# A change to a kernel

A Trainium2 kernel in raw Bass. Each change is traced through the code before it is run; then its result is given, and at the end why.

## The inputs

From the reference program:

~~~python
D_MODEL = 1024
BATCH = 1
SEQ = 512
DEPTH = 1
MOBA_HEADS = 8
MOBA_HEAD_DIM = 64
MOBA_BLOCK = 256
MOBA_TOPK = 3
MOBA_Q_CHUNK = 16
MOBA_WIDTH = MOBA_HEADS * MOBA_HEAD_DIM
DIFF_HEADS = 4
DIFF_HEAD_DIM = 64
DIFF_Q_BLOCK = 128
DIFF_WIDTH = DIFF_HEADS * 2 * DIFF_HEAD_DIM
N_BRANCHES = 2
IN_COLS = 3 * MOBA_WIDTH + 3 * DIFF_WIDTH + N_BRANCHES * D_MODEL
D_FF = -(-8 * D_MODEL // (3 * 256)) * 256
NORM_EPS = 1e-6
SUBLN_EPS = 1e-5
ALIBI_MAX_BIAS = 8.0
NEG = -1e30
GLA_HEADS = 4
GLA_DK = 64
GLA_DV = 128
GLA_GATE_RANK = 16
GLA_GATE_TAU = 16.0
GLA_CHUNK = 64
GLA_QK = GLA_HEADS * GLA_DK
GLA_V = GLA_HEADS * GLA_DV
ATTN_HEADS = 8
ATTN_HEAD_DIM = 64
ATTN_DIM = ATTN_HEADS * ATTN_HEAD_DIM
DILATED_PAIRS = ((128, 1), (512, 4), (2048, 16))
ATTN_BLOCK = 128
MIX_WIDTH = GLA_V + ATTN_DIM
IN_SPLITS = (GLA_QK, GLA_QK, GLA_V, GLA_V, GLA_GATE_RANK, ATTN_DIM, ATTN_DIM, ATTN_DIM)
IN_WIDTH = sum(IN_SPLITS)
D_FF_2 = 2816
CONV_WIDTH = 3
N_MOD = 6
EPS = 1e-6
def setup_inputs(seed=0):
    out = dict(first_inputs(seed))
    for name, value in second_inputs(seed + 1).items():
        if name != "x":
            out[name + "_2"] = value
    return out
def setup_inputs(seed=0):
    import zlib
    import numpy as np
    out = dict(_drawn_inputs(seed))
    spreads = {}
    factors = {'lam_q1': 29.962,
     'b_ada_2': 3.995,
     'norm1_g_2': 8.0,
     'gla_w_gate_2': 2.951,
     'gla_b_gate_2': 40.913,
     'gla_norm_g_2': 8.0,
     'q_norm_g_2': 8.0,
     'k_norm_g_2': 8.0,
     'norm2_g_2': 8.0,
     'conv_b_2': 8.0}
    for name, (base, spread) in spreads.items():
        noise = np.random.default_rng([zlib.crc32(name.encode()), seed]).standard_normal(out[name].shape)
        drawn = base * np.exp(spread * noise) if base else spread * noise
        out[name] = __import__('jax').numpy.asarray(drawn.astype(out[name].dtype))
    for name, factor in factors.items():
        out[name] = (out[name] * factor).astype(out[name].dtype)
    return out
~~~

## The kernel

This version passes the check below. Parts that the changes do not touch are left out, as marked.

~~~python
from contextlib import ExitStack, contextmanager
import numpy as np
import concourse.bass as bass
from concourse import mybir
F32 = mybir.dt.float32
F32R = mybir.dt.float32r
I32 = mybir.dt.int32
ACT = mybir.ActivationFunctionType
ALU = mybir.AluOpType
P = 128
S = 512
NT = S // P
# ... lines 13 to 19 left out
ROWOFF = [0, 128, 384, 768]
# ... lines 21 to 29 left out
    n = 12
    s = 2.0 ** (-8.0 * np.arange(1, n + 1) / n)
    diff = np.arange(4) * 3 + 2
    moba = np.setdiff1d(np.arange(n), diff)
    return s[moba], s[diff]
def slopes_table():
    moba, diff = slopes_first()
    dil = [2.0 ** (-(h + 1)) for h in range(8)]
    return [float(v) for v in moba] + [float(v) for v in np.repeat(diff, 2)] + dil
VEC_COLS = [("norm_mix_pre_g", 8), ("norm_mix_post_g", 8), ("norm_ffn_pre_g", 8), ("norm_ffn_post_g", 8),
            ("norm1_g_2", 8), ("norm2_g_2", 8), ("b_ada_2", 48), ("gla_b_gate_2", 2), ("diff_subln_g", 1),
            ("gla_norm_g_2", 1), ("conv_b_2", 44), ("conv_w_2", 132), ("q_norm_g_2", 1), ("k_norm_g_2", 1)]
VEC_AT = {}
VECS = 0
for _name, _cols in VEC_COLS:
    VEC_AT[_name] = VECS
    VECS += _cols
PHASES = [("mixing", 16, 16, 16), ("w_out", 3, 3, 2), ("ffn", NF, NF - 1, 1), ("down", 8, 8, 8),
          ("gla", 4, 5, 4), ("dilated", 4, 4, 4), ("w_out_2", 3, 3, 2), ("ffn_2", NF, NF - 1, 1), ("down_2", 8, 8, 8)]
UNITS_BEFORE = {name: [sum(p[1 + s] for p in PHASES[:n]) for s in range(SLOTS)]
                for n, (name, *_) in enumerate(PHASES)}
ROUNDS = [(10, "qkgg", 0), (14, "qkgg", 4), (18, "qkgg", 8), (22, "qkgg", 12),
          (26, "qkgga", 16), (31, "qkgga", 22), (36, "qkgg", 28), (40, "ggaa", 32)]
BRANCH_B = (44, 38)
# ... lines 54 to 62 stand in the diff
def turned_other(i, n):
    return 3 * (i if i < 4 else i - 4) + n
def output_of(i, t, half=0):
    _, kinds, u = ROUNDS[i]
    return u + sum(2 if kind == "a" else 1 for kind in kinds[:t]) + half
THIRDS = ((0, 0, 0, 4, 0, 2, 1, 1, 1, 1, 1, 1, 1, 1, 0, 0), (0, 0, 0, 2, 2, 1, 1, 2, 1, 0, 0, 1, 0, 0, 0, 0))
SECOND_SUM_AT = (4, 5)
DOWN = (1, 0, 2)
def gla_slot(n):
    return -n % SLOTS
class Waits:
    def __init__(self, eng):
        self.eng, self.n, self.loop = eng, {}, None
    def next(self, signal, ahead=0, times=1):
        unit, credit = signals[signal.name]
        key = (signal.name, ahead)
        self.n[key] = self.n.get(key, 0) + times
        value = self.n[key] - ahead + credit
        if self.loop is None:
            assert value > 0, f"below 1: {key}"
            return value * unit
        i, per, start = self.loop
        assert key in per, f"not in the loop: {key}"
        assert start[key] + times - ahead + credit > 0, f"starts below 1: {key}"
        return i * (per[key] * unit) + value * unit
    def skip(self, signal, times, ahead=0):
        key = (signal.name, ahead)
        self.n[key] = self.n.get(key, 0) + times
# ... lines 91 to 94 left out
    def repeat(self, times, counts):
        per = {((k[0].name, k[1]) if isinstance(k, tuple) else (k.name, 0)): v for k, v in counts.items()}
        start = {k: self.n.get(k, 0) for k in per}
        with self.eng.Fori(0, times) as i:
# ... lines 99 to 104 left out
        for k in per:
            self.n[k] = start[k] + per[k] * times
signals = {}
def build(nc, a, out):
    with ExitStack() as ctx:
# ... lines 110 to 212 left out
        bank = [ctx.enter_context(nc.psum_tensor(f"bank{i}", [P, S], F32)) for i in range(8)]
        G0, G1, S0, S1, T0, T1, O0, O1 = bank
        G, SB_, TB, OB = (G0, G1), (S0, S1), (T0, T1), (O0, O1)
# ... lines 216 to 221 left out
        sc_ready, sc_read = signal("sc_ready"), signal("sc_read")
# ... lines 223 to 225 left out
        turned0, turned1 = signal("turned0"), signal("turned1")
        o_done = signal("o_done")
        o_sq, o_ms, o_rs, o_normed = signal("o_sq"), signal("o_ms"), signal("o_rs"), signal("o_normed")
# ... lines 229 to 303 left out
        gy_f32, gy_hi, gy_ready = signal("gy_f32"), signal("gy_hi"), signal("gy_ready", credit=1)
        stored = signal("stored", 16)
        TOKENS = (slice(0, S // 2), slice(S // 2, S))
# ... lines 307 to 312 left out
            return hbuf[:, i % 4 // 2, TOKENS[i % 2]]
        def mod_shift(n, k):
            return modc[:, 24 * n + k:24 * n + k + 1]
        def col(name, k=0):
            return cols[:, bass.ds(k + VEC_AT[name], 1)]
        def tile_done(eng, n):
            eng.wait_ge(unit_done[n % SLOTS], n // SLOTS + 2)
        def output_done(eng, u):
            n, half = OUTPUTS[u]
            if half:
                tile_done(eng, n)
            else:
                eng.wait_ge(half_done, HALVED.index(n) + 1)
        def dilated_bank(p, s):
            return O0 if (p, s) == (0, 2) else G[(3 * p + s) % 2]
        def wait_dilated_bank(eng, p, s):
            p, s = divmod(3 * p + s - 2, 3)
            eng.wait_ge((q_staged, k_staged, v_staged)[s], p + 1)
        LATE_BANKS = (T1, S0, S1, G0, G1, T0)
        def output_bank(u):
            return G[u % 2] if u < 34 else LATE_BANKS[(u - 34) % 6]
        def w_out_bank(t):
            return (G0, G1, O1, T0, T1)[t % 5]
        def w_out_half(b, t, h):
# ... lines 337 to 344 stand in the diff
            if i == 7:
                return gate_last[:, t, :]
            return gate_b[:, gate_of(i, t), :] if i < 4 else gate_a[:, gate_of(i, t) % 2, :]
        def branch_output(c):
            i, t = ((4, 4), (5, 4), (7, 2), (7, 3))[c // 2]
            return output_of(i, t, c % 2)
        block = ctx.enter_context(nc.Block())
        @block.gpsimd
        def _(pool):
            w = Waits(pool)
            step = signal("pool_step")
            def then(ins):
                ins.then_inc(step, 1)
                pool.wait_ge(step, w.next(step))
            pool.memset(ones[:, :], 1.0).then_inc(ones_ready, 1)
            pool.wait_ge(ones_ready, w.next(ones_ready))
            then(pool.memset(ident[:, :], 0.0))
            then(pool.affine_select(out=ident[:, :], in_=ident[:, :], compare_op=ALU.not_equal, fill=1.0,
                                    base=0, pattern=[[-1, P]], channel_multiplier=1))
            for t, v in ((blk, 0.0), (eps6, NORM_EPS), (eps5, SUBLN_EPS)):
                then(pool.memset(t[:, :], v))
            then(pool.memset(blk[0:64, 0:64], 1.0))
            then(pool.memset(blk[64:128, 64:128], 1.0))
            pool.drain().then_inc(const_ready, 1)
            def differences(to):
                for r in range(NT):
                    n = P * (r + 1)
                    then(pool.iota(to[:, ROWOFF[r]:ROWOFF[r] + n], pattern=[[-1, n]], base=r * P,
# ... lines 373 to 455 left out
        def _(pe):
# ... lines 457 to 491 left out
            def sum_of_second_half():
                w.skip(sq_g[0], 4)
                w.skip(sq_used[1], 4)
                pe.wait_ge(sq_used[0], w.next(sq_used[0], times=4))
                pe.matmul(S1[:, TOKENS[1]], ones[:, :], sqacc[:, TOKENS[1]], start=True, stop=False)
                pe.wait_ge(sq_g[1], w.next(sq_g[1], times=4))
# ... lines 498 to 535 left out
            def sum_squares():
                w.skip(sq_g[0], 4)
                w.skip(sq_used[1], 4)
                pe.wait_ge(sq_used[0], w.next(sq_used[0], times=4))
                pe.matmul(S0[:, :], ones[:, :], sqacc[:, :], start=True, stop=False)
                pe.wait_ge(sq_g[1], w.next(sq_g[1], times=4))
# ... lines 542 to 598 left out
            for n in range(3):
                value_products(n, (S0, S1, O0, O1))
# ... lines 601 to 603 left out
            value_products(3, (S0, S1, O0, O1))
# ... lines 605 to 609 left out
            unit(O1, 0, h_hi, h_lo)
            pe.wait_ge(v_diff_ready, NT)
            def output_bank_free(u):
                if u in (35, 36):
                    pe.wait_ge(sc_read, 64)
                elif u == 39:
                    pe.wait_ge(turned0, 24)
                elif u in (37, 38):
                    pe.wait_ge(g_free[(u + 1) % 2], 17)
                elif u >= 40:
                    pe.wait_ge(g_free[u % 2], u // 2 - 2)
                elif 2 <= u < 34:
                    pe.wait_ge(g_free[u % 2], u // 2)
            def step(i, n):
                first, kinds, _ = ROUNDS[i]
                t, k = divmod(n, KU)
                slot = (first + t) % SLOTS
                if k == 0:
                    pe.wait_ge(split_ready[slot], w.next(split_ready[slot]))
                half = k // 4 if kinds[t] == "a" else 0
                length = 4 if kinds[t] == "a" else KU
                u = output_of(i, t, half)
                kr = k % length
                if kr == 0:
                    output_bank_free(u)
                hi, lo = (y_hi, y_lo) if kinds[t] == "a" else (h_hi, h_lo)
                for m, (wt, act_) in enumerate(((w_hi, hi), (w_hi, lo), (w_lo, hi))):
                    last = pe.matmul(output_bank(u)[:, :], wt[:, slot, k, :], act_[:, kr, :],
                                     start=(kr == 0 and m == 0), stop=(kr == length - 1 and m == 2))
                if k == KU - 1:
                    last.then_inc(unit_done[slot], 1)
                elif kr == length - 1:
                    last.then_inc(half_done, 1)
# ... lines 643 to 666 stand in the diff
                    pe.wait_ge(turned1, turned_other(i, n)) if i or n else None
                for m in range(maps):
                    at_ = 0
                    for r in rows:
                        for j in range(r + 1):
                            last = pe.transpose(TB[m][:, at_:at_ + P], probs_[:, m, ROWOFF[r] + P * j:ROWOFF[r] + P * j + P],
                                                ident[:, :])
                            at_ += P
                last.then_inc(w_turned, 1)
            def pair_values(i):
                pe.wait_ge(turned0, 3 * i + 3)
                if i >= 1:
                    pe.wait_ge(yb_ready, i)
                if two_maps(i):
                    pe.wait_ge(turned1, turned_other(i, 3))
                    pe.wait_ge(vd_ready, i - 7) if i >= 8 else None
                    for j in range(NT):
                        for m in range(2):
                            h = slice(64 * m, 64 * m + 64)
                            v, turned = ((v_moba[:, j, P * i + 64 * m:P * i + 64 * m + 64], pT_moba) if i < 4 else
                                         (v_dil[:, i % 2, j, h], pT_dil))
                            last = pe.matmul(O0[h, P * j:S], v, turned[:, m, j, P * j:S], start=(j == 0), stop=(j == NT - 1))
                else:
                    for j in range(NT):
                        last = pe.matmul(O0[:, P * j:S], v_diff[:, j, P * (i - 4):P * (i - 3)], pT_diff[:, j, P * j:S],
                                         start=(j == 0), stop=(j == NT - 1))
                last.then_inc(o_done, 1)
# ... lines 694 to 723 stand in the diff
                if i < 7:
                    fill(i, turn2, steps)
                else:
                    fill(i, turn2, 22)
                    pair_values(7)
                    fill(i, 22, 25)
                    pair_squares(7)
                    fill(i, 25, steps)
            def branch_row(n, half, k):
                slot = n % SLOTS
                u = OUTPUTS.index((n, half))
                if k == 0:
                    output_bank_free(u)
                for m, (wt, act_) in enumerate(((w_hi, y_hi), (w_hi, y_lo), (w_lo, y_hi))):
                    last = pe.matmul(output_bank(u)[:, :], wt[:, slot, 4 * half + k, :], act_[:, 4 + k, :],
                                     start=(k == 0 and m == 0), stop=(k == 3 and m == 2))
                if k == 3:
                    last.then_inc(unit_done[slot] if half else half_done, 1)
            for n in range(44, 48):
                pe.wait_ge(split_ready[n % SLOTS], w.next(split_ready[n % SLOTS]))
                late = 3 if n == 44 else 4
                for half in range(2):
                    for k in range(late):
                        branch_row(n, half, k)
# ... lines 748 to 767 left out
            def ffn(read0, read1, squares):
# ... lines 769 to 774 left out
                if squares:
                    three_units_by_halves(0, (T0, O0, O1))
# ... lines 777 to 785 left out
                else:
                    pe.wait_ge(drained_x[1], 5 // 2 + 2)
                    three_units_by_halves(1, (T0, S0, O1))
                    gate()
                with w.repeat(NF - (3 if squares else 2), {**{split_ready[s]: 1 for s in range(2)}, (read0, 1): 1, (read1, 1): 1}):
                    up()
                    gate()
            def down(read):
                pe.wait_ge(f_ready, w.next(f_ready, times=NF - 1))
# ... lines 795 to 813 left out
            for t in range(2):
                last = pe.matmul(TB[t][:, :], wgate[0:16, P * t:P * t + P], glr[0:16, :], start=True, stop=True)
            last.then_inc(z_done, 1)
            head_bank = (S0, S1, O0, O1)
            for n in range(1, 12):
# ... lines 819 to 821 left out
                if n >= 5 and n < 9:
                    h = n - 5
                    pe.wait_ge(gv_staged, w.next(gv_staged))
                    if h == 0:
                        pe.wait_ge(z_copied, w.next(z_copied, times=2))
                    if h >= 2:
                        pe.wait_ge(gv_evac, w.next(gv_evac))
                    for c in range(NCH):
                        last = pe.transpose(TB[h % 2][:, P * c:P * c + P], gvs[:, P * c:P * c + P], ident[:, :])
                    last.then_inc(gv_turned, 1)
                if n >= 4:
                    lv = n - 4
                    pe.wait_ge(lev_ready, w.next(lev_ready))
                    for t in range(2):
                        if lv >= 1:
                            pe.wait_ge(lev_read, w.next(lev_read, times=2))
                        for c in range(NCH):
                            cc = slice(P * c, P * c + P)
                            for m in range(2):
                                half = slice(64 * m, 64 * m + 64)
# ... lines 842 to 851 left out
            pe.wait_ge(g_evac, w.next(g_evac, times=2))
            project(0, 3)
            pe.wait_ge(gv_evac, w.next(gv_evac, times=2))
            pe.wait_ge(lev_read, w.next(lev_read, times=4))
            pe.wait_ge(lev_ready, w.next(lev_ready))
            for t in range(2):
                for c in range(NCH):
                    last = pe.transpose(TB[t][:, P * c:P * c + P], lev[:, 0, t, P * c:P * c + P], ident[:, :])
            last.then_inc(kb_turned, 1)
            project(3, 6)
            pe.wait_ge(kb_evac, w.next(kb_evac, times=2))
            def turn_outputs(c):
                pe.wait_ge(gon_ready, w.next(gon_ready))
                if c >= 2:
                    pe.wait_ge(gy_f32, w.next(gy_f32))
                for h in range(4):
                    last = pe.transpose(TB[c % 2][:, P * h:P * h + P], gon[:, P * h:P * h + P], ident[:, :])
                last.then_inc(gy_done, 1)
            for c in range(NCH):
                cc = slice(P * c, P * c + P)
                if c >= 1:
                    pe.wait_ge(gs_ready, w.next(gs_ready))
                for h in range(4):
                    hh = slice(P * h, P * h + P)
# ... lines 876 to 895 left out
            qk_norm_sums(1)
            turn_outputs(NCH - 1)
            project(19, 24)
            def dilated_step(i, n):
                if i < 11:
                    p, (s, k) = i - 7, divmod(n, KU)
                    if k == 0:
                        wait_dilated_bank(pe, p, s)
                    unit(dilated_bank(p, s), s, h_hi, h_lo, k, k + 1)
                    return
                t, k = divmod(n, KU - 1)
                if n == 0:
                    pe.wait_ge(gy_ready, w.next(gy_ready, times=4))
                    pe.wait_ge(k_staged, 4)
                if (t, k) == (1, 0):
                    pe.wait_ge(v_staged, 4)
                if (t, k) == (2, 0):
                    pe.wait_ge(vd_ready, 4)
                if t == 0 and k >= 4:
                    pe.wait_ge(yb_ready, k + 5)
                products((G0, G1, O1)[t], t, y_hi, y_lo, k, k + 1)
            def dilated_fill(i, n0, n1):
                for n in range(n0, n1):
                    dilated_step(i, n)
# ... lines 920 to 925 stand in the diff
            def dilated_norm_sums(p, m):
                pe.wait_ge((q_staged, k_staged)[m], p + 1)
                pe.wait_ge(qk_rs[0], p + 1) if m else pe.wait_ge(vd_ready, p)
# ... lines 929 to 956 stand in the diff
                    dilated_norm_sums(p + 1, 1)
                dilated_fill(i, norm_k, turn2)
                turn(i, 2)
                if i < 11:
                    dilated_fill(i, turn2, steps)
                else:
                    dilated_fill(i, turn2, OWN_VALUES)
                    pair_values(i)
                    dilated_fill(i, OWN_VALUES, steps)
            pe.wait_ge(yb_ready, 12)
            for t in range(KD):
                if t < 3:
                    unit(w_out_bank(t), t, y_hi, y_lo, 7, 8)
                elif t == 3:
                    pe.wait_ge(half_lo, 2)
                    unit(w_out_bank(t), 0, y_hi, y_lo, rows=((0, 4), (4, 8)))
                elif t == 4:
                    unit(w_out_bank(t), t % SLOTS, y_hi, y_lo)
            def free_x(t, h):
                if (t, h) != (7, 1):
                    earlier = t - 2 if h else t - 5
                    pe.wait_ge(drained_x[earlier % 2], earlier // 2 + 2)
            last_tiles_by_halves(1, y_hi, y_lo, free_x)
            for g in range(2):
# ... lines 981 to 984 left out
        def _(act):
# ... lines 986 to 988 left out
            def then(ins):
                ins.then_inc(act_step, 1)
# ... lines 991 to 1008 left out
            def inverse_rms_of_half(h):
# ... lines 1010 to 1012 left out
                then(act.activation(rstd[:, TOKENS[h]], SB_[h][:, TOKENS[h]], ACT.Ln, scale=1.0 / D, bias=eps6[:, :]))
# ... lines 1014 to 1058 left out
            act.activation(lams[:, 2:4], lams[:, 0:2], ACT.Exp).then_inc(lam_exp, 1)
            split_hi(1)
            inverse_rms(buffered=False, sums=T1)
            split_hi(2)
            for k in range(4):
                normed_hi(k)
            split_hi(0)
            act.wait_ge(rcol_ready, 1)
            tile_done(act, 3)
            for r, from_ in enumerate((S0, S1, O0, O1)):
                act.activation(v_moba[:, r, :], from_[:, :], ACT.Identity, scale=rcol[:, r:r + 1]).then_inc(v_moba_ready, 1)
            for k in range(4, 6):
                normed_hi(k)
            split_hi(1)
            for k in range(6, KD):
                normed_hi(k)
            for s in (2, 0, 1):
                split_hi(s)
            tile_done(act, 8)
            act.activation(qk[:, 0, 0, :], O0[:, :], ACT.Identity, scale=qscale[:, 0:1]).then_inc(qk_ready, 1)
            split_hi(2)
            tile_done(act, 9)
            act.activation(qk[:, 0, 1, :], O1[:, :], ACT.Copy).then_inc(qk_ready, 1)
            def exps(i, r):
                p = ROWOFF[r]
                probs_ = probs if i < 8 else probs_dil
                for m in range(2):
                    act.wait_ge(sc_read, 8 * i + 2 * r + m + 1)
                    act.activation(probs_[:, m, p:p + P * (r + 1)], probs_[:, m, p:p + P * (r + 1)], ACT.Exp, scale=-1.0,
                                   bias=negmaxs[:, r, m:m + 1], accum_out=rowsums[:, r, m:m + 1]).then_inc(e_ready, 1)
            def scale_other(i, r):
                p = (probs if i < 8 else probs_dil)[:, 1, ROWOFF[r]:ROWOFF[r] + P * (r + 1)]
                act.wait_ge(rr_ready, 4 * i + r + 1)
                by = rrows[:, r, 1:2] if two_maps(i) else nlams[:, r:r + 1]
                act.activation(p, p, ACT.Identity, scale=by).then_inc(w_other, 1)
            def store_turned(i, n):
                act.wait_ge(w_turned, 3 * i + n + 1)
                to, from_, sem = (((pT_moba if i < 4 else pT_dil)[:, 1, :, :], T1, turned1) if two_maps(i) else
                                  (pT_diff, T0, turned0))
                if n == 0:
                    act.activation(to[:, 0, 0:2 * P], from_[:, 0:2 * P], ACT.Copy)
                    act.activation(to[:, 1, P:2 * P], from_[:, 2 * P:3 * P], ACT.Copy).then_inc(sem, 1)
                else:
                    r = n + 1
                    act.activation(to[:, 0:r + 1, P * r:P * r + P], from_[:, 0:P * (r + 1)].rearrange("p (j q) -> p j q", q=P),
                                   ACT.Copy).then_inc(sem, 1)
            def store_output(i, t):
                _, kinds, _ = ROUNDS[i]
                u = output_of(i, t)
                kind = kinds[t]
                if kind == "a":
                    return
                output_done(act, u)
                bank_, free = G[u % 2], g_free[u % 2]
                if kind == "q":
# ... lines 1114 to 1126 left out
            def pair_inverse_rms(i):
                act.wait_ge(o_ms, i - 3)
                then(act.activation(rstd[:, :], O1[:, :], ACT.Ln, scale=1.0 / P, bias=eps5[:, :]))
                act.activation(rstd[:, :], rstd[:, :], ACT.Exp, scale=-0.5).then_inc(o_rs, 1)
            def pair_hi(i):
                if two_maps(i):
# ... lines 1133 to 1136 left out
            for i in range(8):
                first, kinds, _ = ROUNDS[i]
# ... lines 1139 to 1207 left out
            def qk_inverse_rms(p, m):
                act.wait_ge(qk_ms, 2 * p + m + 1)
                sums = O1 if p else S1
# ... lines 1211 to 1221 left out
            for t, from_ in enumerate((O0, O1, T1, G0, G1)):
# ... lines 1223 to 1325 left out
            for n in range(12):
# ... lines 1327 to 1333 left out
                elif n < 8:
                    if n >= 5:
                        act.wait_ge(gv_turned, w.next(gv_turned))
                    else:
                        act.wait_ge(b_ready, w.next(b_ready, times=2))
# ... lines 1339 to 1344 left out
                if n == 0:
                    act.wait_ge(z_done, w.next(z_done))
                    for t in range(2):
                        z, l = zs[t]
                        act.activation(z[:, :], TB[t][:, :], ACT.Identity, bias=col("gla_b_gate_2", t)).then_inc(z_copied, 1)
                    act.wait_ge(z_copied, w.next(z_copied, times=2))
# ... lines 1351 to 1360 left out
            act.wait_ge(g_evac, w.next(g_evac, times=13))
            act.activation(gres[:, :, :], gres[:, :, :], ACT.Silu).then_inc(gres_r, 1)
            act.preload_act_table_set("natural_log_exp_and_others")
            def chunk_hi(c):
                act.wait_ge(gy_f32, w.next(gy_f32))
# ... lines 1366 to 1445 left out
            def conv_round(j, gate, up, done, free):
# ... lines 1447 to 1453 left out
                if up is O1:
# ... lines 1455 to 1466 left out
            conv_round(1, G0, O1, 1, conv_gd)
# ... lines 1468 to 1474 left out
        def _(dve):
# ... lines 1476 to 1482 left out
            def then(ins):
                ins.then_inc(dve_step, 1)
# ... lines 1485 to 1594 left out
            for k in range(1, KD):
                normed(k)
                normed_lo(k - 1)
                if k == 4:
                    split_lo(0)
                if k == 6:
                    split_lo(1)
            normed_lo(KD - 1)
            split_lo(2)
            dve.wait_ge(idiff_ready, w.next(idiff_ready))
            then(dve.tensor_copy(fdiff1[:, :], idiff1[:, :]))
            then(dve.tensor_scalar(dist1[:, :], fdiff1[:, :], 0.0, BIG, ALU.is_lt, ALU.mult))
            then(dve.tensor_tensor(dist1[:, :], dist1[:, :], fdiff1[:, :], ALU.add))
            split_lo(0)
            dve.wait_ge(lam_exp, w.next(lam_exp))
            then(dve.tensor_tensor(lams[:, 4:5], lams[:, 3:4], lams[:, 2:3], ALU.subtract))
            then(dve.tensor_scalar(lams[:, 5:6], lams[:, 4:5], -(0.8 - 0.6), None, ALU.add))
            then(dve.tensor_scalar(subg[:, :], col("diff_subln_g"), 1.0 - (0.8 - 0.6), None, ALU.mult))
            for p in range(4):
                then(dve.tensor_tensor(qgain[:, p:p + 1], col("q_norm_g_2"), qscale[:, 8 + p:9 + p], ALU.mult))
            dve.wait_ge(rcol_ready, 1)
            tile_done(dve, 7)
            for r, from_ in enumerate((G0, G1, T0, T1)):
                dve.tensor_scalar(v_diff[:, r, :], from_[:, :], rcol[:, r:r + 1], None, ALU.mult).then_inc(v_diff_ready, 1)
# ... lines 1619 to 1635 stand in the diff
                p0 = (probs if i < 8 else probs_dil)[:, 0, ROWOFF[r]:ROWOFF[r] + P * (r + 1)]
                dve.wait_ge(e_ready, 8 * i + 2 * r + 2)
                ins = dve.reciprocal(rrows[:, r, :], rowsums[:, r, :])
                if two_maps(i):
                    ins.then_inc(rr_ready, 1)
                    dve.wait_ge(rr_ready, 4 * i + r + 1)
                    dve.tensor_scalar(p0, p0, rrows[:, r, 0:1], None, ALU.mult).then_inc(w_ready, 1)
                else:
                    then(ins)
                    dve.tensor_tensor(nlams[:, r:r + 1], rrows[:, r, 1:2], lams[:, 5:6], ALU.mult).then_inc(rr_ready, 1)
            def join_rows(i, r):
                p0 = probs[:, 0, ROWOFF[r]:ROWOFF[r] + P * (r + 1)]
                p1 = probs[:, 1, ROWOFF[r]:ROWOFF[r] + P * (r + 1)]
                dve.wait_ge(w_other, 4 * i + r + 1)
                dve.scalar_tensor_tensor(out=p0, in0=p0, scalar=rrows[:, r, 0:1], in1=p1, op0=ALU.mult,
                                         op1=ALU.add).then_inc(w_ready, 1)
            def store_turned(i, n):
                if not two_maps(i):
                    return
                to = pT_moba if i < 4 else pT_dil
                dve.wait_ge(w_turned, 3 * i + n + 1)
                if n == 0:
                    dve.tensor_copy(to[:, 0, 0, 0:2 * P], T0[:, 0:2 * P])
                    dve.tensor_copy(to[:, 0, 1, P:2 * P], T0[:, 2 * P:3 * P]).then_inc(turned0, 1)
                else:
                    r = n + 1
                    dve.tensor_copy(to[:, 0, 0:r + 1, P * r:P * r + P],
                                    T0[:, 0:P * (r + 1)].rearrange("p (j q) -> p j q", q=P)).then_inc(turned0, 1)
            def gate(i, t):
                at_ = gate_to(i, t)
                u = output_of(i, t)
                dve.wait_ge(g_free[u % 2], u // 2 + 1)
                then(dve.tensor_scalar(at_, at_, 1.0, 3e38, ALU.add, ALU.min))
                then(dve.reciprocal(at_, at_))
            def branch_a(c):
                u = branch_output(c)
                output_done(dve, u)
                dve.tensor_tensor(ma[:, c, :], output_bank(u)[:, :], (gate_last if c >= 6 else gate_a)[:, c % 2, :], ALU.mult).then_inc(g_free[u % 2], 1)
            def pair_norm(i):
                dve.wait_ge(o_rs, i - 3)
                dve.scalar_tensor_tensor(out=O0[:, :], in0=O0[:, :], scalar=subg[:, :], in1=rstd[:, :], op0=ALU.mult,
                                         op1=ALU.mult).then_inc(o_normed, 1)
            def pair_lo(i):
                at_ = i if i < 8 else i - 4
                dve.wait_ge(yb_hi_r, i + 1)
                dve.tensor_tensor(y_lo[:, at_, :], O0[:, :], y_hi[:, at_, :].bitcast(F32), ALU.subtract).then_inc(yb_ready, 1)
            for i in range(8):
# ... lines 1683 to 1688 stand in the diff
                if i >= 4:
                    for r in range(2):
                        join_rows(i, r)
                if i >= 1 and len(ROUNDS[i - 1][1]) == 4:
# ... lines 1693 to 1699 stand in the diff
                    join_rows(i, 2)
                store_turned(i, 0)
                if i >= 5:
                    pair_norm(i - 1)
                    pair_lo(i - 1)
                pair_logits(i, 3)
                scale_rows(i, 3)
                if i >= 4:
                    join_rows(i, 3)
                split_lo((first + 4) % SLOTS)
                store_turned(i, 1)
                if i == 7:
                    gate(i, 0)
                    branch_a(4)
                    gate(i, 1)
                    branch_a(5)
                    branch_a(6)
                    pair_norm(7)
                    pair_lo(7)
                    split_lo((first + 5) % SLOTS)
                    branch_a(7)
                elif len(kinds) == 5:
                    gate(i, 2)
                    split_lo((first + 5) % SLOTS)
# ... lines 1724 to 1867 left out
            def gated_row(j, second=False):
                dve.wait_ge(unit_done[1], w.next(unit_done[1]))
                if second:
                    then(dve.tensor_tensor(cval[:, :], O1[:, :], rstd[:, :], ALU.mult))
# ... lines 1872 to 1933 left out
            dve.wait_ge(const_ready, w.next(const_ready, times=2))
# ... lines 1935 to 1954 left out
            dve.wait_ge(b_ready, w.next(b_ready, times=2))
# ... lines 1956 to 1982 left out
            def level_pick(n):
                for h in range(4):
                    dve.wait_ge(lev_read, w.next(lev_read, ahead=4))
                    dve.wait_ge(lev_done, w.next(lev_done))
                    bank = (S0, S1, O0, O1)[h]
# ... lines 1988 to 1997 left out
            dve.wait_ge(g_evac, w.next(g_evac, times=5))
            dve.sem_inc(lev_ready, 1)
            for n in range(4, 12):
                split_lo(gla_slot(n + 1))
                level_arg(n - 3)
                if 5 <= n < 9:
                    h = n - 5
                    dve.wait_ge(gv_turned, w.next(gv_turned))
                    dve.tensor_copy(gvt[:, :, P * h:P * h + P], TB[h % 2][:, :].rearrange("p (c s) -> p c s", s=P)).then_inc(gv_evac, 1)
# ... lines 2007 to 2013 left out
            for t in range(2):
                dve.tensor_copy(kbt[:, t, :, :], TB[t][:, :].rearrange("p (c s) -> p c s", s=P)).then_inc(kb_evac, 1)
            dve.wait_ge(dec_exp, w.next(dec_exp, times=2))
# ... lines 2017 to 2038 left out
            def chunk_gate(c, between=None):
                dve.wait_ge(gy_ready, w.next(gy_ready, ahead=1))
                dve.tensor_tensor(gyf[:, :].rearrange("p (h q) -> p h q", q=P),
                                  TB[c % 2][:, :].rearrange("p (h q) -> p h q", q=P),
                                  gres[:, :, P * c:P * c + P], ALU.mult).then_inc(gy_f32, 1)
# ... lines 2044 to 2046 left out
            for c in range(NCH):
                if c < NCH - 1:
                    dve.wait_ge(gs_done, w.next(gs_done))
                    for h in range(4):
                        t, half = h // 2, slice(64 * (h % 2), 64 * (h % 2) + 64)
# ... lines 2052 to 2058 left out
                    dve.wait_ge(gs_ready, w.next(gs_ready))
                if c == 0:
                    split_lo(2)
                if c == 1:
                    dilated_distances(0, 1)
                if c >= 1:
                    dve.wait_ge(gy_done, w.next(gy_done))
                dve.wait_ge(gn_ready, w.next(gn_ready))
                for h in range(4):
                    last = dve.tensor_scalar(gon[:, P * h:P * h + P], OB[c % 2][:, P * h:P * h + P], grs[:, c % 2, h:h + 1],
                                             None, ALU.mult)
                last.then_inc(gon_ready, 1)
                if c == 0:
                    dve.wait_ge(seen_ln, 1)
                    dilated_distances(0, 0)
                if c >= 1:
                    chunk_gate(c - 1, (lambda: normed_q(0)) if c == 2 else None)
                if c == 2:
                    split_lo(0)
            normed_k(0)
            dve.wait_ge(gy_done, w.next(gy_done))
            chunk_gate(NCH - 1)
            split_lo(1)
            def store_dilated_values(p):
                dve.wait_ge(vd_turned, p + 1)
                dve.tensor_copy(v_dil[:, p % 2, :, :], O1[:, :].rearrange("p (j q) -> p j q", q=P)).then_inc(vd_ready, 1)
            for i in range(8, 12):
# ... lines 2086 to 2098 stand in the diff
                    split_lo(0)
                pair_logits(i, 3)
                scale_rows(i, 3)
                if i < 11:
                    normed_q(p + 1)
                store_turned(i, 1)
                if i < 11:
                    dilated_distances(p + 1, 0)
                    dilated_distances(p + 1, 1)
                    split_lo(1)
                    normed_k(p + 1)
                store_turned(i, 2)
            pair_lo(11)
            clear_sum()
            def add_to_x(mod, s, banks):
                def each(g, c):
                    dve.wait_ge(unit_done[g if s is None else s], w.next(unit_done[g if s is None else s]))
                    dve.scalar_tensor_tensor(out=at_k(xT, c), in0=banks[g][:, :], scalar=modc[:, bass.ds(c + mod, 1)],
                                             in1=at_k(xT, c), op0=ALU.mult, op1=ALU.add).then_inc(drained_x[g], 1)
                return each
            w.start(unit_done, "w_out_2")
            for t in range(5):
                slot = t % SLOTS
                dve.wait_ge(unit_done[slot], w.next(unit_done[slot]))
                dve.scalar_tensor_tensor(out=xT[:, t, :], in0=w_out_bank(t)[:, :], scalar=modc[:, 16 + t:17 + t],
# ... lines 2124 to 2185 left out
            def conv_gated(j, gate, up, free0, free1):
# ... lines 2187 to 2191 left out
                if up is O1:
# ... lines 2193 to 2203 left out
            conv_gated(1, G0, O1, conv_gd, conv_up)
# ... lines 2205 to 2212 left out
def kernel(**inputs):
# ... lines 2214 to 2227 left out
    for i, (_, kinds, _) in enumerate(ROUNDS):
        mix += [heads[i + 1]["qk".index(kind)] if kind in "qk" else (gates if kind == "g" else branch).pop(0) for kind in kinds]
# ... lines 2230 to 2257 left out
~~~

## The check

Each version is built for the chip and then run in the instruction-level simulator with its race detector on. The run must end, and the outputs must be finite and agree with the reference within bounds. A version can fail by a data race, a semaphore race, a deadlock, NaN or inf, wrong values, a read of memory that it has not written, or a refusal by the build. The simulator fills memory that was never written with NaN and refuses most reads of bytes that still belong to an earlier tile.

## Change 1, to the kernel above

~~~diff
--- before.py
+++ after.py
@@ -54,9 +54,11 @@
 HALVED = [first + t for first, kinds, _ in ROUNDS for t, kind in enumerate(kinds) if kind == "a"] + [44, 45, 46, 47]
 OUTPUTS = [(first + t, half) for first, kinds, _ in ROUNDS for t, kind in enumerate(kinds)
            for half in ((0, 1) if kind == "a" else (1,))] + [(n, half) for n in range(44, 48) for half in (0, 1)]
-TURNS = {4: (5, 9, 9, 13, 17, 23), 5: (5, 9, 9, 15, 21, 28)}
-LAST_TURNS = (5, 9, 9, 12, 15, 20)
-DILATED_TURNS = {24: (2, 5, 9, 11, 11, 15, 19, 20), 21: (1, 4, 8, 8, 9, 13, 13, 18)}
+TURNS = {4: (9, 9, 17, 23), 5: (9, 9, 21, 28)}
+LAST_TURNS = (9, 9, 15, 20)
+SCORES = ((0, 0), (1, 0), (0, 1), (1, 3), (0, 3), (1, 1), (0, 2), (1, 2))
+SCORES_DONE = {(0, 0): 1, (1, 0): 1, (0, 1): 2, (1, 3): 3, (0, 3): 3, (1, 1): 4, (0, 2): 5, (1, 2): 5}
+DILATED_TURNS = {24: (4, 9, 11, 15, 19, 20), 21: (3, 8, 8, 13, 13, 18)}
 OWN_VALUES = 20
 def two_maps(i):
     return i < 4 or i >= 8
@@ -337,8 +339,12 @@
             if b:
                 return ((G0, G1, O1), (T0, T1, O0))[h][t - 5]
             return ((T0, O0, O1), (T1, G0, G1))[h][t - 5]
-        def scores_at(r):
-            return P if r == 1 else 0
+        def scores_of(m, r):
+            if r == 3:
+                return SB_[m][:, :]
+            if r == 1:
+                return O1[:, 2 * P * m:2 * P * m + 2 * P]
+            return TB[m][:, 0:P] if r == 0 else TB[m][:, P:S]
         def gate_of(i, t):
             return 2 * (i % 4) + t - (0 if i == 7 else 2)
         def gate_to(i, t):
@@ -643,24 +649,28 @@
             def fill(i, n0, n1):
                 for n in range(n0, n1):
                     step(i, n)
-            def pair_scores(i, r):
-                n, at_ = P * (r + 1), scores_at(r)
+            def pair_scores(i):
                 qk_ = qk if i < 8 else qk_dil
-                for m in range(2):
-                    if r == 0 and i >= 1:
-                        pe.wait_ge(sc_read, 8 * i - 1 + m)
-                    if r >= 2:
-                        pe.wait_ge(sc_read, 8 * i + 2 * r - 1 + m)
-                    h = slice(64 * m, 64 * m + 64)
-                    ins = pe.matmul(SB_[m][:, at_:at_ + n], qk_[h, i % 2, 0, P * r:P * r + P], qk_[h, i % 2, 1, 0:n],
+                if i >= 1:
+                    pe.wait_ge(turned0, 3 * i)
+                    pe.wait_ge(sc_read, 8 * i)
+                    if two_maps(i - 1):
+                        pe.wait_ge(turned1, turned_other(i - 1, 3))
+                if i in (6, 7):
+                    pe.wait_ge(o_rs, i - 5)
+                for m, r in SCORES:
+                    n, h = P * (r + 1), slice(64 * m, 64 * m + 64)
+                    ins = pe.matmul(scores_of(m, r), qk_[h, i % 2, 0, P * r:P * r + P], qk_[h, i % 2, 1, 0:n],
                                     start=True, stop=True)
-                    if r >= 1:
+                    if (m, r) in ((1, 0), (0, 1), (0, 3), (1, 1), (1, 2)):
                         ins.then_inc(sc_ready, 1)
             def turn(i, n):
                 rows = ((0, 1), (2,), (3,))[n]
                 maps = 2 if two_maps(i) else 1
                 probs_ = probs if i < 8 else probs_dil
                 pe.wait_ge(w_ready, 4 * i + rows[-1] + 1)
+                if n == 0:
+                    pe.wait_ge(sc_read, 8 * i + 6)
                 pe.wait_ge(turned0, 3 * i + n) if i or n else None
                 if maps == 2:
                     pe.wait_ge(w_other, 4 * i + rows[-1] + 1)
@@ -694,30 +704,26 @@
             def pair_squares(i):
                 pe.wait_ge(o_sq, i - 3)
                 pe.wait_ge(o_rs, i - 4) if i >= 5 else None
+                pe.wait_ge(sc_read, 8 * min(i + 1, 7) + 4)
                 pe.matmul(O1[:, :], ones[:, :], sqacc[:, :], start=True, stop=True).then_inc(o_ms, 1)
             for i in range(8):
                 steps = KU * len(ROUNDS[i][1])
-                values, scores2, turn0, scores3, turn1, turn2 = LAST_TURNS if i == 7 else TURNS[len(ROUNDS[i][1])]
+                squares, turn0, turn1, turn2 = LAST_TURNS if i == 7 else TURNS[len(ROUNDS[i][1])]
                 if i == 0:
                     pe.wait_ge(qk_ready, 2)
                 else:
                     for t in range(2):
                         u = output_of(i - 1, t)
                         pe.wait_ge(g_free[u % 2], u // 2 + 1)
-                pair_scores(i, 0)
-                pair_scores(i, 1)
-                fill(i, 0, values)
+                pair_scores(i)
                 if i >= 1:
                     pair_values(i - 1)
-                pair_scores(i, 2)
-                fill(i, values, scores2)
+                fill(i, 0, squares)
                 if i >= 5:
                     pair_squares(i - 1)
-                fill(i, scores2, turn0)
+                fill(i, squares, turn0)
                 turn(i, 0)
-                fill(i, turn0, scores3)
-                pair_scores(i, 3)
-                fill(i, scores3, turn1)
+                fill(i, turn0, turn1)
                 turn(i, 1)
                 fill(i, turn1, turn2)
                 turn(i, 2)
@@ -920,6 +926,7 @@
             def turn_dilated_values(p):
                 pe.wait_ge(v_staged, p + 1)
                 pe.wait_ge(qk_rs[1], p + 1)
+                pe.wait_ge(sc_read, 8 * (p + 8) + 4)
                 for j in range(NT):
                     last = pe.transpose(O1[:, P * j:P * j + P], next_v[:, P * j:P * j + P], ident[:, :])
                 last.then_inc(vd_turned, 1)
@@ -929,28 +936,23 @@
                 pe.matmul(O1[:, :], blk[:, :], qk_sq[:, m, :], start=True, stop=True).then_inc(qk_ms, 1)
             for i in range(8, 12):
                 steps = 24 if i < 11 else 21
-                turned, values, turn0, norm_q, scores3, turn1, norm_k, turn2 = DILATED_TURNS[steps]
+                turned, turn0, norm_q, turn1, norm_k, turn2 = DILATED_TURNS[steps]
                 p = i - 8
                 pe.wait_ge(q_taken, p + 1)
                 pe.wait_ge(k_taken, p + 1)
-                pair_scores(i, 0)
-                pair_scores(i, 1)
+                if i == 8:
+                    pe.wait_ge(gy_f32, w.next(gy_f32, times=2))
+                pair_scores(i)
+                if i > 8:
+                    pair_values(i - 1)
                 dilated_fill(i, 0, turned)
                 turn_dilated_values(p)
-                dilated_fill(i, turned, values)
-                if i > 8:
-                    pair_values(i - 1)
-                pair_scores(i, 2)
-                dilated_fill(i, values, turn0)
-                if i == 8:
-                    pe.wait_ge(gy_f32, w.next(gy_f32, times=2))
+                dilated_fill(i, turned, turn0)
                 turn(i, 0)
                 dilated_fill(i, turn0, norm_q)
                 if i < 11:
                     dilated_norm_sums(p + 1, 0)
-                dilated_fill(i, norm_q, scores3)
-                pair_scores(i, 3)
-                dilated_fill(i, scores3, turn1)
+                dilated_fill(i, norm_q, turn1)
                 turn(i, 1)
                 dilated_fill(i, turn1, norm_k)
                 if i < 11:
@@ -1619,17 +1621,17 @@
             split_lo(1)
             split_lo(2)
             def pair_logits(i, r):
-                n, at_, p = P * (r + 1), scores_at(r), ROWOFF[r]
+                n, p = P * (r + 1), ROWOFF[r]
                 probs_ = probs if i < 8 else probs_dil
                 if i >= 8 and r == 0:
                     dve.wait_ge(dist_ready, 2 * (i - 7))
                 for m in range(2):
-                    dve.wait_ge(sc_ready, 6 * i + (1 if r <= 1 else 2 * r - 1) + m)
+                    dve.wait_ge(sc_ready, 5 * i + SCORES_DONE[m, r])
                     if i >= 1:
                         dve.wait_ge(w_turned, 3 * i - 2 + max(r - 1, 0))
                     dve.sem_inc(passed, 1)
                     dist = dist1[:, p:p + n] if i < 8 else dist_dil[:, m, p:p + n]
-                    dve.tensor_tensor_reduce(probs_[:, m, p:p + n], SB_[m][:, at_:at_ + n], dist,
+                    dve.tensor_tensor_reduce(probs_[:, m, p:p + n], scores_of(m, r), dist,
                                              slope[:, 2 * i + m:2 * i + m + 1], 3e38, ALU.add, ALU.min,
                                              negmaxs[:, r, m:m + 1]).then_inc(sc_read, 1)
             def scale_rows(i, r):
@@ -1683,6 +1685,7 @@
                 first, kinds, _ = ROUNDS[i]
                 pair_logits(i, 0)
                 pair_logits(i, 1)
+                pair_logits(i, 2)
                 split_lo((first + 2) % SLOTS)
                 for r in range(2):
                     scale_rows(i, r)
@@ -1693,7 +1696,6 @@
                     gate(i - 1, 3)
                 if 1 <= i <= 4:
                     pair_lo(i - 1)
-                pair_logits(i, 2)
                 split_lo((first + 3) % SLOTS)
                 scale_rows(i, 2)
                 if i >= 4:
@@ -2086,13 +2088,13 @@
                 p = i - 8
                 pair_logits(i, 0)
                 pair_logits(i, 1)
+                pair_logits(i, 2)
                 split_lo(2)
                 scale_rows(i, 0)
                 scale_rows(i, 1)
                 store_dilated_values(p)
                 if i > 8:
                     pair_lo(i - 1)
-                pair_logits(i, 2)
                 scale_rows(i, 2)
                 store_turned(i, 0)
                 if i < 11:
~~~

### Trace

**1. Hunks in order.**
- Constants: the turn tables shrink to four and six entries. `SCORES` and `SCORES_DONE` are new.
- `scores_of` replaces `scores_at`. Row 0 goes to TB[m] columns 0:128, row 2 to TB[m] 128:512, row 1 to O1 256m:256m+256, and row 3 to SB_[m].
- `pair_scores(i)` issues all eight products at once with five increments of `sc_ready`. It waits on `turned0`, `sc_read`, `turned1` and `o_rs`.
- `turn(i, 0)` gains `sc_read >= 8i+6`.
- `pair_squares` gains an `sc_read` wait on O1. In the first loop, scores and values move to the start of the round.
- `turn_dilated_values` gains `sc_read`. In the dilated loop, the `gy_f32` wait and `pair_values` move up.
- DVE: `pair_logits` uses `5*i + SCORES_DONE` and `scores_of`, and row 2 is read right after row 1 in both loops.

**2. Do the shapes and counts agree?** Row 2 has n=384, and TB[m][:, P:S] is 384 wide. Row 1 has 256, row 3 has 512, row 0 has 128. The PE increments on (1,0), (0,1), (0,3), (1,1), (1,2), which is five per pair. `SCORES_DONE` gives 1, 2, 3, 4, 5 at those places, and each product's value is reached at or after its own completion. For i=0 the waits are 1,1,2,4,5,5,3,3; for i=11 they start at 56. The `sc_read` count stays eight per pair, in row order, so `exps` with `8*i + 2*r + m + 1` still holds. The counts are sound.

**3. Are the banks free at the start of a pair?**
- i=0: `pe.wait_ge(v_diff_ready, NT)` covers T0 and T1, and `qk_ready, 2` covers O1. S0 and S1 were already the score banks.
- i=5: `turned0 >= 15` and `sc_read >= 40` free T0, S0 and S1. T1 was last filled by pair 4's scores, and those reads are inside the 40.
- i=4: `turned_other(3, 3)` = 12 covers T1.
- O1 holds the sums of `pair_squares(i-1)` from round 5 on. Pair 6 waits `o_rs >= 1` and pair 7 waits 2, the ends of the reads for pairs 4 and 5.
- i=8: the moved `gy_f32` wait covers the last chunk gates' reads of TB. `turn_outputs` awaited `gon_ready`, so O1 has been read.
- i=9..11: the norm sums in O1 come before `k_taken`. The increment of `k_taken` is left out.

**4. Is a score overwritten before it is read?** Turning row 0/1 writes T0, and T1 for two maps; `pe.wait_ge(sc_read, 8 * i + 6)` follows all reads of rows 0 to 2. `pair_squares(6)` in round 7 waits `8*7+4 = 60`, and `pair_squares(7)` waits 60 as well. `turn_dilated_values(3)` waits 92. Output 34 uses T1 and has no wait of its own, a fresh hazard because pair 7 now puts scores there. It begins at step 16 of round 7, while `turn(7, 0)` stands at step 9 and waits for 62 reads, which covers T1. Outputs 35 and 36 wait for 64. The i=11 product into O1 waits `vd_ready, 4`, which is behind the 92. All close by address.

**5. Can the moves deadlock?** `pair_values(i-1)` needs `yb_ready` i-1, hence `pair_lo(i-2)`, which DVE issues in round i-1. `pair_logits(i, 2)` needs `sc_ready` 5i+5, which PE raises without waiting inside the eight products, and `w_turned` 3i-1 from the earlier round. `pair_scores(i)` now waits for `turned0` 3i. Where ACT issues its third `store_turned` is left out, so that cannot be closed here; nothing printed makes a cycle.

**6. Do two row tiles meet in one bank?** m=0 uses partitions 0:64 and m=1 uses 64:128, so they are different row tiles. T0 and S0 take only m=0; T1 and S1 only m=1. O1 takes both, (0,1) third and (1,1) sixth. Between them stands (0,3), on the row tile of (0,1). The Trainium skill states that matmuls start and complete in program order, but states no exact overlap window, so this stays a lesser doubt.

**7. Does DVE read a bank while PE writes it?** Pair 0, PE order: (0,0) T0; (1,0) T1, `sc_ready` = 1; (0,1) O1, = 2; (1,3) S1; (0,3) S0, = 3; (1,1) O1, = 4; (0,2) T0; (1,2) T1, = 5. DVE's first read, of `TB[0][:, 0:P]`, starts at `sc_ready >= 1`. PE goes on to (0,2), writing `TB[0][:, P:S]`. Is there a wait before it? The loop body over `SCORES` holds no wait at all; the removed lines `pe.wait_ge(sc_read, 8 * i + 2 * r - 1 + m)` were the ones that stood between. Conversely the DVE read does not wait for value 5. So the two are ordered neither way. They touch disjoint columns, but the same bank and all four quadrants.

**8. Does disjointness of columns help?** The Trainium skill's PSUM page says a TensorE write and a VectorE access on one bank and quadrant raise PSUM_COLLISION even at disjoint columns, and that guarding is by bank and quadrant, not by address. Before the change, row 0's read waited on the increment of row 1 of the same map (`6*i + 1 + m`), after the last write of that bank for the moment, and row 2's write waited for row 1's read. That protection is gone.

**9. The other instances.** The T1 read of (1,0) against (1,2) has the same form. In O1, the read of (0,1) starts at value 2, while (1,1) writes columns 256:512 afterwards with no wait. Products (1,3) and (0,3) lie between and give DVE time, but that is duration, not a semaphore. In later rounds DVE reaches `pair_logits(i, 0)` after its own remaining work, while PE needs only `turned0`, `sc_read` and the like, so a late DVE read can land on (0,2).

**10. Weighing.** By address everything closes, and the counts and re-use of O1, T0 and T1 are carefully guarded. What remains is the missing order between DVE's early reads and PE's later writes into the same bank, in every pair from the first. If the detector compared only bytes the version could pass; by the bank rule it should report a conflict first at T0 or O1. The row-tile doubt and the unseen ACT order rank below. The forecast is a PSUM bank conflict.

Verdict before the run: it fails with a data race (chance of passing: 36 in 100).

### Result

The version failed with a data race.

~~~text
PsumBankConflict: PSUM bank conflict (core 0): PE WRITE(bank7) and the earlier PE WRITE(bank7) both use PSUM bank 7, partitions 0-31, and nothing orders them: the earlier instruction is PE instruction #259 and engine PE is only synchronized with PE instructions through #256. PSUM collision: two Tensor Engine matmuls from different row tiles (stationary operands at SBUF partitions 0 and 64, tiling mode 64x128) write the same PSUM bank quadrant (partitions 0-127 and 0-127) without ordering. The PE array runs different row tiles of one tiling mode concurrently; on trn2 this is NRT error 1004 (PSUM_COLLISION) at 4 or more fp32 columns per matmul and silently wrong sums at 1-2 columns.
Prior Instruction I-890 :  PE Matmult out=[dt.float32@bank7_set:[[512, 128], [1, 256]]] in=[dt.float32@qk_96_set+512:[[2048, 64], [1, 256]], dt.float32@qk_96_set+128:[[2048, 64], [1, 128]]] start_tensor_calc=True stop_tensor_calc=True tile_size=(64, 128) tile_position=(0, 0)  update:S[sc_ready]++1
Current Instruction I-893 :  PE Matmult out=[dt.float32@bank7_set+256:[[512, 128], [1, 256]]] in=[dt.float32@qk_96_set+131584:[[2048, 64], [1, 256]], dt.float32@qk_96_set+131200:[[2048, 64], [1, 128]]] start_tensor_calc=True stop_tensor_calc=True tile_size=(64, 128) tile_position=(64, 0)  update:S[sc_ready]++1
~~~

## Trying a fix

Step 6 names it: I-890 is (0,1), row tile 0; I-893 is (1,1), row tile 64. Both write O1, bank7; PE is synchronized through #256, short of #259. (1,1) needs a completion wait. Steps 7 to 9 show early DVE reads needing each bank's last score write.

~~~diff
--- before.py
+++ after.py
@@ -58,5 +58,5 @@
 LAST_TURNS = (9, 9, 15, 20)
 SCORES = ((0, 0), (1, 0), (0, 1), (1, 3), (0, 3), (1, 1), (0, 2), (1, 2))
-SCORES_DONE = {(0, 0): 1, (1, 0): 1, (0, 1): 2, (1, 3): 3, (0, 3): 3, (1, 1): 4, (0, 2): 5, (1, 2): 5}
+SCORES_DONE = {(0, 0): 5, (1, 0): 5, (0, 1): 4, (1, 3): 3, (0, 3): 3, (1, 1): 4, (0, 2): 5, (1, 2): 5}
 DILATED_TURNS = {24: (4, 9, 11, 15, 19, 20), 21: (3, 8, 8, 13, 13, 18)}
 OWN_VALUES = 20
@@ -660,4 +660,6 @@
                     pe.wait_ge(o_rs, i - 5)
                 for m, r in SCORES:
+                    if (m, r) == (1, 1):
+                        pe.wait_ge(sc_ready, 5 * i + 3)
                     n, h = P * (r + 1), slice(64 * m, 64 * m + 64)
                     ins = pe.matmul(scores_of(m, r), qk_[h, i % 2, 0, P * r:P * r + P], qk_[h, i % 2, 1, 0:n],
~~~

The wait for 5i+3 counts (0,1) and (0,3), both issued before it, so (1,1) follows the other row tile and PE cannot block itself. Row 0 reads now follow (0,2) and (1,2), and row 1 reads follow (1,1). The eight products still need no DVE read between them. Five increments per pair remain. The main risks are the left-out ACT order behind turned0 and a hidden reuse of O1 or T1 in later rounds. Chance of passing: 80 in 100.

The patched version passed the check.

The run confirms that the patched version passes; it was not run on a chip. The patch cures the reported fault. The `SCORES_DONE` values were not tested alone. It orders slightly more than needed: `5 * i + 2` already covers (0,1), so (1,1) now also follows (0,3), in another bank. DVE reads no score before all eight products are done, so that overlap is given up.

## Why change 1 failed

The deciding rule is on the Trainium skill's PSUM page: different row tiles may not access one bank at the same time, and software must order them. Before the change row 1 lay in `SB_[m]`, so each bank took scores of one row tile only.

Whether the two writes overlap on a chip is unclear: (1,3) and (0,3) stand between, and matmuls start and complete in program order.

The trace in hindsight. The forecast of a PSUM bank conflict was right, but steps 7 to 10 rested it on DVE reads against later PE writes. The reported pair was named in step 6 and left as "a lesser doubt". Step 10 is false in "The row-tile doubt and the unseen ACT order rank below": that pair was the first report. The counts of step 2 hold.

The DVE fault was not reported, and no run tested it alone. The patched version does not have it: both row 0 reads wait for 5i+5, the completion of (1,2), and both row 1 reads for 5i+4, that of (1,1).

Steps 3 and 5 left `k_taken` and the ACT order open on left-out lines; the patched version keeps those waits and passes.

To carry over. When matmuls of different row tiles of one tiling mode write one PSUM bank and quadrant, check that a wait or an explicit drain separates them, even for disjoint columns. Check as well that another engine's read of a bank and quadrant is ordered against every matmul written there: it follows the matmul, or the matmul waits for it.
